# A change to a kernel

A Trainium2 kernel in raw Bass. Each change is traced through the code before it is run; then its result is given, and at the end why.

## The inputs

From the reference program:

~~~python
D_MODEL = 1024
BATCH = 1
SEQ = 256
DEPTH = 2
HEAD_DIM = 64
NA_HEADS = 8
GQA_Q_HEADS = 8
GQA_KV_HEADS = 2
GRID_W = 64
NA_WIN_ROWS = 8
NA_WIN_COLS = 16
SWA_WINDOW = 128
SWA_BLOCK = 128
ROPE_THETA = 10000.0
PEER_HEADS = 8
PEER_N_KEYS = 128
PEER_N_EXPERTS = PEER_N_KEYS * PEER_N_KEYS
PEER_TOPK = 16
PEER_KEY_DIM = 256
PEER_CHUNK = 128
N_BRANCH = 2
EPS = 1e-6
NA_WIDTH = NA_HEADS * HEAD_DIM
GQA_Q_WIDTH = GQA_Q_HEADS * HEAD_DIM
GQA_KV_WIDTH = GQA_KV_HEADS * HEAD_DIM
IN_SPLITS = (NA_WIDTH, 2 * NA_WIDTH, 3 * NA_WIDTH,
             3 * NA_WIDTH + GQA_Q_WIDTH,
             3 * NA_WIDTH + GQA_Q_WIDTH + GQA_KV_WIDTH,
             3 * NA_WIDTH + GQA_Q_WIDTH + 2 * GQA_KV_WIDTH)
IN_COLS = IN_SPLITS[-1] + N_BRANCH * D_MODEL
CTX_LEN = 256
D_MIX = D_MODEL
W_ATTN = D_MIX // 4
W_FOURIER = D_MIX // 4
W_CONV = D_MIX // 4
W_POOL = D_MIX // 4
N_Q_HEADS = W_ATTN // HEAD_DIM
N_KV_HEADS = 2
Q_PER_KV = N_Q_HEADS // N_KV_HEADS
N_FOURIER_HEADS = 4
def setup_inputs(seed=0):
    out = dict(first_inputs(seed))
    for name, value in second_inputs(seed + 1).items():
        if name != "x":
            out[name + "_2"] = value
    return out
def setup_inputs(seed=0):
    import zlib
    import numpy as np
    out = dict(_drawn_inputs(seed))
    spreads = {}
    factors = {'norm_mix': 6.101,
     'gate_bias': 8.0,
     'qk_norm': 7.759,
     'na_rpb': 3.153,
     'swa_sink': 8.0,
     'norm_ffn': 5.435,
     'g_norm1_2': 5.109,
     'g_norm2_2': 10.591,
     'q_norm_g_2': 8.0,
     'k_norm_g_2': 8.0,
     'conv_dw_b_2': 55.588,
     'conv_ln_g_2': 64.0,
     'conv_ln_b_2': 64.0,
     'pool_scale_2': 7.326}
    for name, (base, spread) in spreads.items():
        noise = np.random.default_rng([zlib.crc32(name.encode()), seed]).standard_normal(out[name].shape)
        drawn = base * np.exp(spread * noise) if base else spread * noise
        out[name] = __import__('jax').numpy.asarray(drawn.astype(out[name].dtype))
    for name, factor in factors.items():
        out[name] = (out[name] * factor).astype(out[name].dtype)
    return out
~~~

## The kernel

This version passes the check below. Parts that the changes do not touch are left out, as marked.

~~~python
import math
from contextlib import ExitStack
import numpy as np
import concourse.bass as bass
from concourse import mybir
FP32 = mybir.dt.float32
U32 = mybir.dt.uint32
ALU = mybir.AluOpType
ACT = mybir.ActivationFunctionType
AX = mybir.AxisListType
P = 128
D = 1024
KD = D // P
T = 256
TT = T // P
DEPTH = 2
EPS = 1e-6
HD = 64
NA_HEADS = 8
GQA_HEADS = 8
GRID_W = 64
GRID_H = T // GRID_W
WIN_ROWS, WIN_COLS = 8, 16
SWA_WINDOW = 128
THETA = 10000.0
KEYS = 128
TOPK = 16
PEER_HEADS = 8
HALVES = 2 * PEER_HEADS
CONV = 31
CONV_PAD = CONV // 2
POOL_WINDOWS = (2, 4, 8, 16)
D_FF = 2816
KF = D_FF // P
N_MOD = 6 * KD
# ... lines 36 to 42 stand in the diff
TM_WIDE = WIDE
MOD_PAD = P // WIDE
MOD_ROUNDS = N_MOD // (WIDE * WIDE)
MOD_STEPS = MOD_ROUNDS * KD
MOD_FIRST, MOD_NORM = (1, 2), (2, 2)
MOD_UNITS = [[u for u in range(N_GATE) if l == 0 or u != 8] for l in range(DEPTH)]
MOD_TURN, MOD_MERGE, MOD_QUERY = 1, 1, 3
MOD_AHEAD = 2
GQA_ORDER = [h for pair in zip(range(4), range(4, 8)) for h in pair]
ATT2_ORDER = [0, 2, 1, 3]
def columns(parts):
    at, out = 0, {}
    for name, n in parts:
        out[name] = (at, n)
        at += n
    return out, at
C1, C1_N = columns([
    ("ones_d", P), ("head_mean", P), ("rot1", P), ("ident", P), ("iota16", TOPK), ("eps", 1), ("cond", 2 * KD)]
    + [(f"{n}{l}", w) for l in range(DEPTH) for n, w in (
        ("b_mod", N_MOD), ("g_mix", KD), ("g_ffn", KD), ("g_qk", 4), ("gate_bias", N_GATE), ("sink", GQA_HEADS),
        ("sub_keys", 2 * KEYS))]
    + [("cos1", 2 * T), ("sin1", 2 * T), ("swa_mask", 2 * T), ("na_mask", 2 * T)])
C1_FIXED = C1["cos1"][0]
C2, C2_N = columns([(f"{n}{l}", w) for l in range(DEPTH) for n, w in (
    ("g1", KD), ("g2", KD), ("g_q", 1), ("g_k", 1), ("dw_w", 2 * CONV), ("dw_b", 2),
    ("ln_g", 2), ("ln_b", 2), ("pool_scale", 2))] + [
    ("ones_c", P), ("dft_d", 2 * P), ("dft_n", 2 * TT * T), ("pool", len(POOL_WINDOWS) * TT * T),
    ("rot2", P), ("cos2", 2 * T), ("sin2", 2 * T)])
C2_VECTORS = C2["ones_c"][0]
C2_CONTEXT = C2["rot2"][0]
KEPT_QUERIES = (1, 2, 3, 4)
TILES_MIX1 = (N_MOD * KD + (N_QK1 + N_V1 + N_GATE) * KD + 2 * KD * 4 + KD * KD
              + (HALVES - 2 * len(KEPT_QUERIES)) * KD)
TILES_MIX2 = (N_FM2 + TM_WIDE) * KD + 4 + 2 + 4 + KD * KD
TILES_FFN2 = 2 * KF * KD + KD * KF
TILES_CONTEXT = (TILES_MIX2, TILES_FFN2 + 2 * KD)
TILES_L2 = (N_FM2 + TM_WIDE) * KD + 4 + 4 + 2 + KD * KD + 2 * KF * KD + KD * KF
def blocks(tiles):
    return -(-tiles // BT)
ENDS = [sum(blocks(TILES_MIX1 + TILES_CONTEXT[m]) for m in range(l + 1)) for l in range(DEPTH)]
N_BLOCKS = -(-sum(blocks(TILES_MIX1 + TILES_CONTEXT[l]) + blocks(TILES_L2) for l in range(DEPTH)) // RING) * RING
# ... lines 84 to 90 stand in the diff
Y_AT = 4
UP_AT = 8
SIDE_AT = 2
DIAGS = 8
CONTEXT_AT = (8, 4)
FFN_AT, FFO_AT = 18, 84
def beside(l, n):
    q, last = divmod(n, GROUP)
    beat = q - CONTEXT_AT[1]
    if l == 0 or last != GROUP - 1 or q % TILE_GROUPS < 2 * Y_AT:
        return False
    return FFO_AT <= beat < FFO_AT + 2 * KD or FFN_AT <= beat < FFO_AT and q % 2 == 1
def last_beside(l, t):
    return max(n for n in range(t * SLOTS, (t + 1) * SLOTS) if beside(l, n))
ON_PE = [[n for n in range(PICKS) if not beside(l, n)] for l in range(DEPTH)]
PLACE = [{n: p for p, n in enumerate(ON_PE[l])} for l in range(DEPTH)]
CONTEXT_FM = (5, 6, 7, 8, 0, 1, 2, 3, 4)
CONTEXT_UNITS = 8
TOKEN_FM = (5, 6, 7, 8, 0, 1, 2, 3, 4)
NORMS_AFTER = 8
TAPS_FIRST = 22
TAPS_BEFORE = {4: 3, 5: 4, 6: 4, 7: 4, 8: 3}
TAPS_THEN = 10
TAPS_LAST = 3
MIX_BEFORE = ("dft", "dft", "pool")
OUT_BESIDE = 4
OUT_BEFORE_PW, OUT_AFTER_PW = {("G1", 2): (2, 3), ("G0", 3): (6,), ("G1", 3): (7,)}, ((0, 1), (4, 5))
MIX_BETWEEN = {("G0", 0): ("dft",), ("G1", 0): ("pool",), ("G0", 1): ("mean",), ("G1", 1): ("four", "four"), ("G0", 2): ("var",),
               ("G1", 2): ("plin", "plin")}
PAIRS_AHEAD = 2
PROBS = 2 * (PAIRS_AHEAD + 1)
def context_items(l):
    beats = {}
    def put(beat, name, n=1):
        beats.setdefault(beat, []).extend([name] * n)
    if l == 0:
        put(2, "cnorm")
        for i in range(N_FM2):
            put(14 + 2 * i, "cfm")
        for j in range(3):
            put(27 + 2 * j, "chn")
        for t in range(TT):
            put(34 + 3 * t, "ctm")
        for u in range(CONTEXT_UNITS):
            put(38 + 3 * u, "cS")
            put(47 + 3 * u, "cT")
            put(51 + 3 * u, "cO")
        for beat, name in ((61, "cmean"), (64, "cdft"), (67, "cdft"), (70, "cpool"), (73, "cdft"), (74, "cpool"),
                           (77, "cfour"), (78, "cfour"), (79, "cplin"), (80, "cplin"), (81, "cvar"),
                           (89, "cpw"), (90, "cpw")):
            put(beat, name)
        for n in range(KD):
            put(94 + 2 * n, "cout")
    else:
        put(2, "cfnorm")
        for j in range(KF):
            put(FFN_AT + 3 * j, "cffn")
            put(FFN_AT + 3 * j + 1, "cffn")
        for n in range(KD):
            put(FFO_AT + 2 * n, "cffo")
        for beat, name in ((107, "cknorm"), (116, "ckey"), (117, "cval"), (120, "ckn")):
            put(beat, name)
    return beats
HEADS_FIRST = 4
LATE_PIECE = 3
def late_query(h):
    return (2 * KD * (h - HEADS_FIRST + 1) - 1) // LATE_PIECE
LATE_COPY = {late_query(h) + 1: h for h in range(HEADS_FIRST, PEER_HEADS)}
LATE_SCORE = {late_query(h) + 2: h for h in range(HEADS_FIRST, PEER_HEADS)}
LATE_END = max(LATE_SCORE)
# ... lines 161 to 167 stand in the diff
        nonlocal at
        table.setdefault(name, []).extend(range(at, at + n))
        at += n
    def attention(name, units, beside=None, layer=None):
        for kind, p in attention_order(units // 2)[PAIRS_AHEAD if beside else 0:]:
            if layer is not None:
                for between in MIX_BETWEEN.get((kind, p), ()):
                    add(f"{between}{layer}")
            if kind in "TO" or kind == "S" and beside:
                add(name + kind, 2)
            elif beside:
                add(beside)
    for l in range(DEPTH):
        for name, n in (("norm", 1), ("qk", 2), ("headnorm", 1), ("qk", 1), ("headnorm", 1), ("qk", 1), ("headnorm", 1),
                        ("qk", 1), ("headnorm", 1), ("qk", 1), ("headnorm", 1), ("attS", 2), ("qk", 1), ("headnorm", 2),
                        ("val", TT), ("attS", 2), ("rot", 2), ("val", 1), ("rot", 1)):
            add("att%dS" % l if name == "attS" else f"{name}{l}", n)
        attention(f"att{l}", N_GATE, f"gate{l}")
        add(f"branch{l}", 8)
        for name, n in (("out", 4), ("fnorm", 1)):
            add(f"{name}{l}", n)
        for name in QUERY_ORDER:
            add(f"{name}{l}")
        context = context_items(l)
        for q in range(GROUPS):
            if q in LATE_SCORE:
                add(f"score{l}")
            if q + 1 in LATE_COPY:
                add(f"query{l}")
            if q == ROWS_AT:
                add(f"rows{l}", 2)
            if q == TILE_GROUPS + UP_AT // GROUP:
                add(f"ytr{l}", 2)
            for name in context.get(q - CONTEXT_AT[l], ()):
                add(name)
        add(f"ytr{l}", 2)
    for l in range(DEPTH):
        for name, n in (("fm", 1), ("norm2_", 1), ("fm", NORMS_AFTER - 1), ("hn2_", 3), ("fm", N_FM2 - NORMS_AFTER),
                        ("tm", TT), ("rot2_", 2)):
            add(f"{name}{l}", n)
        for name in MIX_BEFORE:
            add(f"{name}{l}")
        attention(f"attx{l}", 8, layer=l)
        for name, n in (("pw", 2), ("out2_", KD - OUT_BESIDE), ("ffn", 1), ("fnorm2_", 1),
                        ("ffn", 2 * KF - 1), ("ffo", 8)):
            add(f"{name}{l}", n)
    return table
def attention_order(pairs):
    steps = [("S", p) for p in range(PAIRS_AHEAD)]
    for p in range(pairs):
        steps.append(("G0", p))
        steps.append(("T", p))
        if p + PAIRS_AHEAD < pairs:
            steps.append(("S", p + PAIRS_AHEAD))
        steps.append(("G1", p))
        steps.append(("O", p))
    return steps
ITEMS = item_table()
def program(nc, stream, consts1, consts2, x_in, ctx_in, na_bias, experts, out):
    ctx = ExitStack()
    with ctx:
        def sb(name, shape, dt=FP32):
            return ctx.enter_context(nc.sbuf_tensor(name, shape, dt))
        ring = sb("ring", [P, RING, BT, P])
        x1 = sb("x1", [P, KD, T])
        h1 = sb("h1", [P, KD, T])
        c1 = sb("c1", [P, C1_FIXED])
        lent = sb("lent", [P, C1_N - C1_FIXED])
        xc = sb("xc", [P, KD, T])
        key_c = sb("key_c", [P, DEPTH, T])
        val_c = sb("val_c", [P, DEPTH, TT, P])
        small = sb("small", [P, 4 * 512])
        mx = sb("mx", [P, PROBS, 2])
        neg_mx = sb("neg_mx", [P, PROBS, 2])
        total = sb("total", [P, PROBS, 2])
        sink_e = sb("sink_e", [P, PROBS, 2])
        arena = sb("arena", [P, ARENA])
        work = [ctx.enter_context(nc.psum_tensor(f"work{b}", [P, 512], FP32)) for b in range(4)]
        sc_t = sb("sc_t", [P, KD, MOD_PAD])
        mod_row = sb("mod_row", [P, 2, 512])
# ... lines 248 to 252 left out
        def carve(*shape):
# ... lines 254 to 256 left out
            assert used[0] <= ARENA, used[0]
# ... lines 258 to 282 left out
        rows = carve(ROWS, 2 * D)
# ... lines 284 to 300 left out
        expert = carve(PICKS).bitcast(U32)
        expd = carve(PICKS)
        ssum = carve(HEADS)
        gate = carve(PICKS)
        dot = carve(PICKS)
        gel = carve(PICKS)
# ... lines 307 to 406 left out
        block_full = [sem(f"block_full{s}") for s in range(RING)]
        block_free = [sem(f"block_free{s}") for s in range(RING)]
        rows_full = [sem(f"rows_full{s}") for s in range(ROWS)]
        rows_free = [sem(f"rows_free{s}") for s in range(ROWS)]
# ... lines 411 to 469 left out
        def _(sp):
            sp.dma_start(x1[:, :, :], x_in.rearrange("k p t -> p k t")).then_inc(sem("x_loaded"), 16)
            sp.wait_ge(sem("x_loaded"), 16)
            for s in range(RING):
                sp.dma_start(ring[:, s, :, :].rearrange("p a b -> p (a b)"), stream[s, :, :])\
                  .then_inc(block_full[s], 16)
            with sp.Fori(1, N_BLOCKS // RING) as i:
                for s in range(RING):
                    sp.wait_ge(block_free[s], i)
                    sp.dma_start(ring[:, s, :, :].rearrange("p a b -> p (a b)"),
                                 stream[bass.ds(i * RING + s, 1), :, :].rearrange("a p n -> p (a n)"))\
# ... lines 481 to 485 left out
        def _(pool):
# ... lines 487 to 489 left out
            for l in range(DEPTH):
# ... lines 491 to 514 left out
                for n in range(PICKS):
# ... lines 516 to 519 left out
                    if n == (LATE_END + 1) * GROUP + ROWS:
# ... lines 521 to 525 left out
                    m = l * PICKS + n
                    if m >= ROWS:
                        pool.wait_ge(rows_free[m % ROWS], m // ROWS)
                    pool.indirect_dma_start(rows[:, m % ROWS, :], None, experts[l],
                                            bass.IndirectOffsetOnAxis(ap=expert[:, n:n + 1], axis=0))\
                        .then_inc(rows_full[m % ROWS], 16)
                pool.wait_ge(bank_full, ITEMS["cout" if l == 0 else "cffo"][KD - 1] + 1)
                m = (l + 1) * PICKS - 1
                if l:
                    pool.dma_start(c2[:, 0:C2_VECTORS], consts2[:, 0:C2_VECTORS]).then_inc(sem("c2_loaded"), 16)
                    pool.wait_ge(rows_full[m % ROWS], 16 * (m // ROWS + 1))
# ... lines 537 to 553 left out
        def _(pe):
# ... lines 555 to 563 left out
            def tile():
                b, j = divmod(at[0], BT)
                if j == 0:
                    pe.wait_ge(block_full[b % RING], 16 * (b // RING + 1))
                at[0] += 1
                return ring[:, b % RING, j, :]
            def read(n=1):
                for end in range(at[0] - n + 1, at[0] + 1):
                    if end % BT == 0:
                        b = end // BT - 1
                        late = any(last - RING <= b < last for last in ENDS)
                        (kept if late else owed).append(block_free[b % RING])
            def tiles(n):
                b, j = divmod(at[0], BT)
                assert j + n <= BT
                if j == 0:
                    pe.wait_ge(block_full[b % RING], 16 * (b // RING + 1))
                at[0] += n
                return ring[:, b % RING, j:j + n, :].rearrange("p a b -> p (a b)")
# ... lines 583 to 619 left out
            def sum_of_part(name, part):
                b = bank(name)
                pe.wait_ge(sem("sq_part"), part)
                for i in range(2):
                    mm(b[:, 0:T], k1("ones_d"), sq_part[:, i * T:(i + 1) * T], i == 0, False)
# ... lines 625 to 686 left out
            for l in range(DEPTH):
# ... lines 688 to 712 left out
                sum_of_part(f"norm{l}", 2 * l + 1)
# ... lines 714 to 716 left out
                def head_sums(j):
                    w = 2 * T if j < 6 else T
                    b = bank(f"headnorm{l}", j)
                    pe.wait_ge(sem("sq_head"), 7 * l + j + 1)
                    mm(b[:, 0:w], k1("head_mean"), sq1[:, j, 0:w], inc=bank_full)
                def scores_of(p):
                    pe.wait_ge(sem(f"qk_normed{l}"), 4)
                    score_pair(f"att{l}", units, p)
                def rotate(j):
                    w = 2 * T if j < 2 else T
                    b = bank(f"rot{l}", j)
                    pe.wait_ge(sem(f"qk_normed{l}"), 5 + j)
                    src = qk1[:, 8 + 2 * j:10 + 2 * j, :].rearrange("p a b -> p (a b)")
                    mm(b[:, 0:w], k1("rot1"), src[:, 0:w], inc=bank_full)
                def behind_pair(j):
                    if j:
                        head_sums(j - 1)
                    if j == 5:
                        scores_of(0)
                pairs(f"qk{l}", N_QK1, KD, lambda k: h1[:, k, :], first=f"h_mix{l}", after=behind_pair)
                head_sums(6)
                wide = [bank(f"val{l}", t) for t in range(TT)]
                for k in range(KD):
                    w = tiles(WIDE)
                    for t in range(TT):
                        mm(wide[t][:, :], h1[:, k, t * P:(t + 1) * P], w, k == 0, k == KD - 1,
                           inc=bank_full if k == KD - 1 else None)
                    read(WIDE)
                scores_of(1)
                rotate(0)
                rotate(1)
                b = bank(f"val{l}", TT)
                ws = [tile() for _ in range(KD)]
                for t in range(TT):
                    for k in range(KD):
                        mm(b[:, t * P:(t + 1) * P], h1[:, k, t * P:(t + 1) * P], ws[k], k == 0, k == KD - 1,
                           inc=bank_full if (t == TT - 1 and k == KD - 1) else None)
                read(KD)
                rotate(2)
                attention(f"att{l}", units, prob, prob_t, (f"rotated{l}", 3, f"val{l}", TT),
                          f"gate{l}", mod_beside)
                mod_steps(MOD_TURN)
                copied(pe, f"att{l}O", 15)
                for j in range(4):
                    for half in range(2):
                        b = bank(f"branch{l}", 2 * j + half)
                        for a in range(2):
                            group(b[:, a * T:(a + 1) * T], 4, lambda k: o1[:, 4 * half + k, :], a == 1)
                    if j == 0:
                        mod_turn(0)
                mod_steps(MOD_MERGE)
                mod_turn(1)
                pe.wait_ge(sem("merged"), 4 * (l + 1))
                pairs(f"out{l}", KD, KD, lambda k: merged[:, k, :])
                sk = k1("sub_keys", l)
                def query(h):
                    b = bank(f"query{l}", h - 1)
                    pe.wait_ge(sem(f"query{h}_loaded"), 16 * (l + 1))
                    for half in range(2):
                        for k in range(KD):
                            if h == 1 and half == 0:
                                pe.wait_ge(sem("h_ffn_pool"), l * KD + k + 1)
                            mm(b[:, half * T:(half + 1) * T], kept_tile(h, half, k), h1[:, k, :], k == 0, k == KD - 1,
                               inc=bank_full if (half == 1 and k == KD - 1) else None)
                def score(h):
                    b = bank(f"score{l}", h - 1)
                    copied(pe, f"query{l}", h - 1)
                    for t in range(TT):
                        for half in range(2):
                            i = 2 * t + half
                            mm(b[:, i * KEYS:(i + 1) * KEYS], qp[:, 2 * h + half, t * P:(t + 1) * P],
                               sk[:, half * KEYS:(half + 1) * KEYS], inc=bank_full if i == 3 else None)
                def first_rows():
                    pe.wait_ge(sem("mod_set"), MOD_ROUNDS * (l + 1))
                    for k in range(KD):
                        transpose_to(tok[0][:, k, :], h1[:, k, 0:P], k1("ident"), sem("tok") if k == KD - 1 else None)
                def second_rows():
                    for a in range(2):
                        b = bank(f"rows{l}", a)
                        for i in range(4):
# ... lines 797 to 803 stand in the diff
                    at_diag = PLACE[l][n]
                    pe.wait_ge(sem(f"weighed{l}"), n + 1)
                    pe.wait_ge(rows_full[s], 16 * ((l * PICKS + n) // ROWS + 1))
                    half_done = sem("half_summed") if n == PICKS - 1 else None
                    for a in range(2):
                        mm(y_acc[t][:, a * 512:(a + 1) * 512], diag[:, at_diag % DIAGS, :], up[:, s, a * 512:(a + 1) * 512],
                           j == 0, j == SLOTS - 1 and (l == 0 or t == TT - 1), inc=rows_free[s] if a else half_done)
                def late_queries():
                    for h in range(HEADS_FIRST, PEER_HEADS):
                        b = bank(f"query{l}", h - 1)
                        held = h in KEPT_QUERIES
                        if held:
                            pe.wait_ge(sem(f"query{h}_loaded"), 16 * (l + 1))
                        for half in range(2):
                            for k in range(KD):
                                w = kept_tile(h, half, k) if held else tile()
                                mm(b[:, half * T:(half + 1) * T], w, h1[:, k, :], k == 0, k == KD - 1,
                                   inc=bank_full if (half == 1 and k == KD - 1) else None)
                                if not held:
                                    read()
                                yield
                ahead = at[0]
                assert ahead % BT == 0 and WIDE * WIDE == BT == 2 * KD
                at[0] += MOD_AHEAD * BT
                first_block = at[0] // BT
                ws = [tile() for _ in range(2 * KD)]
                behind = at[0]
                def first_query_raw():
                    sum_of_part(f"fnorm{l}", 2 * l + 2)
                    b = bank(f"q0_{l}", 0)
                    for half in range(2):
                        for k in range(KD):
                            if half == 0:
                                pe.wait_ge(sem("gx"), l * KD + k + 1)
                            mm(b[:, half * P:(half + 1) * P], ws[half * KD + k], gx[:, k, 0:P],
                               k == 0, k == KD - 1, inc=bank_full if (half == 1 and k == KD - 1) else None)
                        if half == 0:
                            sum_of_last(f"fnorm{l}", f"sq_ffn{l}")
                def first_query():
                    b = bank(f"q0_{l}", 1)
                    for half in range(2):
                        for k in range(KD):
                            mm(b[:, half * P:(half + 1) * P], ws[half * KD + k], gx[:, k, P:2 * P],
                               k == 0, k == KD - 1, inc=bank_full if (half == 1 and k == KD - 1) else None)
                def first_score(t):
                    b = bank(f"s0_{l}", t)
                    copied(pe, f"q0_{l}", t)
                    if t:
                        pe.wait_ge(sem("q0_scaled"), l + 1)
                    for half in range(2):
                        mm(b[:, half * KEYS:(half + 1) * KEYS], qp[:, half, t * P:(t + 1) * P],
                           sk[:, half * KEYS:(half + 1) * KEYS], inc=bank_full if half else None)
                first_query_raw()
                at[0] = ahead
                mod_steps(1)
                first_score(0)
                mod_steps(MOD_AHEAD - 1)
                at[0] = behind
                mod_steps(MOD_QUERY - MOD_AHEAD)
                assert mod_at[0] == MOD_STEPS
                first_query()
                owed.append(block_free[first_block % RING])
                mod_turn(2)
                query(1)
                first_score(1)
                first_rows()
                for h in range(2, HEADS_FIRST):
                    query(h)
                    score(h - 1)
                score(HEADS_FIRST - 1)
                late = late_queries()
                def add_side(t):
                    m = l * PICKS + last_beside(l, t)
                    pe.wait_ge(rows_free[m % ROWS], m // ROWS + 1)
                    for a in range(2):
                        mm(y_acc[t][:, a * 512:(a + 1) * 512], k1("ident"), y_side[:, a * 512:(a + 1) * 512],
                           False, t < TT - 1, inc=sem(f"summed{l}") if a else None)
                def add_up(t, a):
                    b = bank(f"ytr{l}", 2 * t + a)
                    pe.wait_ge(sem(f"y_row{l}"), 2 * t + a + 1)
                    if t == TT - 1 and a == 0:
                        owed.append(kept.pop(0))
                    for i in range(4):
                        transpose_to(b[:, i * P:(i + 1) * P], y_row[:, (4 * a + i) * P:(4 * a + i + 1) * P],
                                     k1("ident"), bank_full if i == 3 else owed.pop(0) if owed else None)
                def context_mixers():
                    kc = lambda name: k2(name, view=c2_c)
                    for beat in range(94 + 2 * KD):
                        i, odd = divmod(beat - 14, 2)
                        unit, phase = divmod(beat - 38, 3)
                        if beat == 2:
                            square_sum("cnorm", "sq_c", k1("ones_d"), lambda k: h_c[:, k, :], KD, T, 2)
                        elif 0 <= i < N_FM2 and not odd:
                            group(bank("cfm", i)[:, 0:T], KD, lambda k: h_c[:, k, :], True, ("h_c", 1) if i == 0 else None)
                        elif beat in (27, 29, 31):
                            j = (beat - 27) // 2
                            b = bank("chn", j)
                            pe.wait_ge(sem("sq_head_c"), j + 1)
                            mm(b[:, 0:T], k1("head_mean"), sq_c[:, j, :], inc=bank_full)
                        elif beat in (34, 37):
                            t = (beat - 34) // 3
                            b = bank("ctm", t)
                            if t == 0:
                                ws = [tiles(TM_WIDE) for _ in range(KD)]
                            for k in range(KD):
                                mm(b[:, 0:N_TM2 * P], h_c[:, k, t * P:(t + 1) * P], ws[k][:, 0:N_TM2 * P],
                                   k == 0, k == KD - 1, inc=bank_full if k == KD - 1 else None)
                            if t:
                                read(KD * TM_WIDE)
                        elif 38 <= beat < 75 and phase == 0 and unit < CONTEXT_UNITS + 3:
                            if unit >= 3:
                                u = unit - 3
# ... lines 916 to 1026 left out
                for t in range(TT):
                    if t:
                        pe.wait_ge(sem(f"dotted{l}"), TILE_GROUPS)
                    for j in range(SLOTS):
# ... lines 1031 to 1036 left out
                        if l and n == PICKS - 2 * GROUP:
# ... lines 1038 to 1197 left out
            at_end = N_BLOCKS // RING * 16
            for s in range(RING):
                pe.wait_ge(block_full[s], at_end)
        @block.scalar
        def _(act):
# ... lines 1203 to 1247 left out
            for l in range(DEPTH):
# ... lines 1249 to 1295 left out
                b = A.full(f"fnorm{l}")
                A.free(f(rnorm_f, b[:, 0:T], ACT.Sqrt, bias=k1("eps")), f"fnorm{l}")
# ... lines 1298 to 1317 left out
                def weigh_slots(ns):
                    c = slice(ns[0], ns[-1] + 1)
                    A.step(f(gel[:, c], dot[:, c], ACT.Gelu))
                    for n in ns:
# ... lines 1322 to 1326 left out
                        if place >= DIAGS:
                            m = l * PICKS + ON_PE[l][place - DIAGS]
                            act.wait_ge(rows_free[m % ROWS], m // ROWS + 1)
# ... lines 1330 to 1478 left out
                def sums_out(t, a):
                    m = l * PICKS + (t + 1) * SLOTS - 1
# ... lines 1481 to 1484 left out
                    elif l == 0 or t == TT - 1:
                        act.wait_ge(rows_free[m % ROWS], m // ROWS + 1)
# ... lines 1487 to 1619 left out
        def _(dve):
# ... lines 1621 to 1673 left out
            for l in range(DEPTH):
# ... lines 1675 to 1755 left out
                copied(dve, f"fnorm{l}", 0)
# ... lines 1757 to 1842 left out
                def dots(q):
# ... lines 1844 to 1849 left out
                    for n in range(q * GROUP, (q + 1) * GROUP):
                        m = l * PICKS + n
                        V.need(f"rows_full{m % ROWS}", 16 * (m // ROWS + 1))
                        row = down[:, m % ROWS, :].rearrange("p (k t) -> p k t", t=P)
# ... lines 1854 to 1857 left out
                def add_beside(n):
                    t, j = divmod(n, SLOTS)
                    m = l * PICKS + n
                    V.need(f"weighed{l}", n + 1)
                    V.need(f"rows_full{m % ROWS}", 16 * (m // ROWS + 1))
                    if not any(beside(l, m) for m in range(t * SLOTS, n)):
                        if t:
                            V.full(f"ytr{l}", 2 * t - 1)
                        ins = v.tensor_scalar(y_side, up[:, m % ROWS, :], gel[:, n:n + 1], None, ALU.mult)
                    else:
                        ins = stt(y_side, up[:, m % ROWS, :], gel[:, n:n + 1], y_side, ALU.mult, ALU.add)
                    ins.then_inc(rows_free[m % ROWS], 1)
                    V.need(f"rows_free{m % ROWS}", m // ROWS + 1)
# ... lines 1871 to 2359 left out
~~~

## The check

Each version is built for the chip and then run in the instruction-level simulator with its race detector on. The run must end, and the outputs must be finite and agree with the reference within bounds. A version can fail by a data race, a semaphore race, a deadlock, NaN or inf, wrong values, a read of memory that it has not written, or a refusal by the build. The simulator fills memory that was never written with NaN and refuses most reads of bytes that still belong to an earlier tile.

## Change 1, to the kernel above

~~~diff
--- before.py
+++ after.py
@@ -36,7 +36,7 @@
 SCALE = HD ** -0.5
 MASKED = -1e30
 BT = 16
-RING = 4
+RING = 3
 N_QK1, N_V1, N_GATE = 13, 5, 2 * KD
 N_FM2, N_TM2 = 9, 3
 WIDE = 4
@@ -84,7 +84,7 @@
 SLOTS = PEER_HEADS * TOPK
 PICKS = TT * SLOTS
 HEADS = TT * PEER_HEADS
-ROWS = 8
+ROWS = 9
 GROUP = 2
 GROUPS = PICKS // GROUP
 TILE_GROUPS = SLOTS // GROUP
@@ -161,7 +161,7 @@
 ROWS_AT = late_query(PEER_HEADS - 1)
 RANKED = (0, 3)
 QUERY_ORDER = ["q0_", "s0_", "q0_", "query", "s0_"] + ["query", "score"] * (HEADS_FIRST - 2) + ["score"]
-ARENA = 30960
+ARENA = 33008
 def item_table():
     at, table = 0, {}
     def add(name, n=1):
@@ -797,7 +797,7 @@
                             transpose_to(b[:, i * P:(i + 1) * P], h1[:, 4 * a + i, P:2 * P], k1("ident"),
                                          bank_full if i == 3 else None)
                 def slot(n):
-                    if PICKS - 4 <= n < PICKS - 1:
+                    if PICKS - RING <= n < PICKS - 1:
                         owed.append(kept.pop(0))
                     t, j = divmod(n, SLOTS)
                     s = (l * PICKS + n) % ROWS
~~~

### Trace

1. The diff, hunk by hunk.
- `RING = 3`: shrinks `ring` by one slot of BT*P*4 = 8192 bytes per partition, drops one `block_full`/`block_free` pair, and alters `N_BLOCKS` and the `late` window.
- `ROWS = 9`: gives `rows` one more slot, adds one `rows_full`/`rows_free` pair, and changes every `m % ROWS`.
- `ARENA = 33008`: adds 2048 fp32 elements.
- `slot(n)`: the range becomes `PICKS - RING <= n < PICKS - 1`.

2. Does space still fit? `ring` loses 8192 bytes per partition; the arena gains 2048*4 = 8192, exactly one `rows` slot of 2*D elements. The sum does not move.

3. Does the block count close? TILES_MIX1 = 384+272+64+64+64 = 848, or 53 blocks. Layer 0 with context has 1026 tiles, 65 blocks; layer 1 has 1392, 87 blocks. Each TILES_L2 is 706, 45 blocks. The sum is 242, rounded to 243 instead of 244. SP runs 81 rounds of 3 and the tail wait is 81*16, so the counts agree.

4. Are withheld frees all returned? ENDS = [65, 152], so blocks 62, 63, 64 and 149, 150, 151 go into `kept`. `slot` pops at n = 253 and 254, and `add_up` pops once at t = 1, a = 0. Three entries meet three pops; formerly four met four.

5. Does ROWS = 9 hold? Pick m = 8 now uses slot 8 without waiting. Pick m = 9 waits `rows_free[0] >= 1`, given by n = 0's `inc=rows_free[s] if a`. Pick m = 256 uses slot 4 and waits for 28; its earlier picks 4, 13, ..., 247 number 28. The last, m = 511, uses slot 7 and waits for 56. PE, ACT and DVE waits use the same `m // ROWS` formula. This ring is consistent.

6. Context token weights: cfm consumes 72 tiles, so `ws = [tiles(TM_WIDE) for _ in range(KD)]` covers relative tiles 72..103, which lie in blocks 4, 5 and 6. All three stay unread until t = 1. Block 6 needs block 3's slot. Block 3 ends with tile 63, and cfm 8's matmuls at beat 30 follow its read, before beat 34. Three slots suffice provided that free leaves on those matmuls.

7. Query look-ahead: `ahead = at[0]` is asserted to be a block boundary. Call its block B. `at[0] += MOD_AHEAD * BT` skips B and B+1, and `ws = [tile() ...]` immediately executes `pe.wait_ge(block_full[b % RING], ...)` for B+2. B and B+1 are consumed only afterwards, by `mod_steps`. With three slots, B+2 occupies the slot of B-1, so SP first waits for `block_free` from B-1. With four slots it took B-2's slot.

8. Has PE already issued B-1's free? B-1 ends with the last tile of `pairs(f"out{l}", ...)`. `read` only appends `block_free[...]` to `owed`; it emits no instruction. An owed increment must ride on a later PE instruction: `add_up` shows it, with `bank_full if i == 3 else owed.pop(0) if owed else None`. The printed loops call `read()` after the matmul, and a group's final matmul already carries `bank_full`. Between the `out` pairs and the `ws` wait stand only `sk`, function definitions, the assertion and arithmetic, with no PE instruction. The bodies of `pairs` and `mm` are left out, so the exact attachment on out's last matmul is not visible.

9. Running layer 0 by that pattern: PE issues out's last matmul with `bank_full`; B-1's free sits in `owed`. PE then waits for B+2. SP has loaded B and B+1 and waits for B-1's `block_free`. The first matmul that could carry it is in `first_query_raw` (`sum_of_part`), behind PE's own wait. PE waits for SP and SP for PE. With RING = 4, B-2's free could ride on matmuls of the last out block, so the same wait was met.

10. Weighing: the counts, space, `kept` and rows all balance. The look-ahead needs B, B+1 and B+2 resident plus one block whose free is still owed, four slots in all. Timing cannot relieve the cycle, since it follows PE's instruction order. It would be avoided only if an unprinted helper issued the free before PE's wait, against the visible pattern. The forecast is a deadlock in layer 0 at the first query.

Verdict before the run: it deadlocks (chance of passing: 14 in 100).

### Result

The version deadlocked.

~~~text
DeadlockException: Deadlock detected!
simulate(): machine quiescent with 7 timeline(s) still parked — deadlock:
  Core 0: SP waits for PE, PE waits for SP.
  The program has branches, so an instruction said to be still to come may never run.
  Core 0: SP is stuck at I-20607 (FusedRegOps, just before kernel.py:479): block_free0 (Sem103) is 15 and must be >= 16. PE I-3245 (Matmult, kernel.py:558) would add 1, but comes 1 instruction after I-3244, where PE is stuck; 65 more instructions would add to it.
  Core 0: PE is stuck at I-3244 (EventSemaphore, just before kernel.py:558): block_full0 (Sem100) is 256 and must be >= 272. SP I-69 (DMACopy, kernel.py:479) adds 16 on each pass of its loop, and SP is stuck in that loop at I-20607.
  Core 0: PL is stuck at I-107 (EventSemaphore, just before kernel.py:509): rnorm_f (Sem141) is 0 and must be >= 1. DVE I-15132 (Reciprocal, kernel.py:1757) would add 1, but DVE is stuck at it; 1 more instruction would add to it.
  Core 0: ACT is stuck at I-10105 (Activation, kernel.py:1297): bank_full (Sem124) is 97 and must be >= 98. PE I-3266 (Matmult, kernel.py:558) would add 1, but comes 13 instructions after I-3244, where PE is stuck; 469 more instructions would add to it.
  Core 0: DVE is stuck at I-15132 (Reciprocal, kernel.py:1757): bank_free1 (Sem126) is 24 and must be >= 25. ACT I-10105 (Activation, kernel.py:1297) would add 1, but ACT is stuck at it; 117 more instructions would add to it.
~~~

## Trying a fix

Steps 7 to 9 found it. With B = 46, PE I-3244 wants block 48, `block_full0` 272 against 256. SP I-20607 wants block 45's free, `block_free0` 16 against 15, which rides on I-3245. A repair can issue that matmul before the wait.

~~~diff
--- before.py
+++ after.py
@@ -827,8 +827,9 @@
                 at[0] += MOD_AHEAD * BT
                 first_block = at[0] // BT
-                ws = [tile() for _ in range(2 * KD)]
-                behind = at[0]
+                ws = []
+                behind = at[0] + 2 * KD
                 def first_query_raw():
                     sum_of_part(f"fnorm{l}", 2 * l + 2)
+                    ws.extend([tile() for _ in range(2 * KD)])
                     b = bank(f"q0_{l}", 0)
                     for half in range(2):
~~~

`sum_of_part` uses no streamed tile, and its matmuls carry the owed free, so SP can load block 48 before PE waits for it. `at[0]` still stands at `first_block * BT` then, and `behind` keeps its value. No count or space changes. The risk is a later place, in left-out context or second-layer code, that also needs four blocks; the printed 72 to 103 span needs three. Chance of passing: 77 in 100.

The patched version passed the check.

The pass confirms that issuing `sum_of_part` ahead of the `tile()` wait ends the cycle in both layers, and that no later place in this program needs a fourth slot; the patched version was not run on a chip. The patch cures the fault. All lines of the change stay, and only the wait for the look-ahead block moves behind `sum_of_part`, which reads no streamed tile. The printed code shows no other place to mend.

## Why change 1 failed

The rule comes from the code: `read` emits nothing, so a free in `owed` needs a later PE instruction to carry it, and that instruction has to precede any PE wait that depends on the free. Before the change, four slots gave block B+2 the slot of B-2, which was freed earlier. A chip would likely hang too (not run), since both queues wait on semaphores that only the other can advance.

The trace in hindsight. Steps 7 to 9 decided it, and they hold.

Step 8 rested on the left-out bodies of `pairs` and `mm`. The result settles that doubt, since the increment rides on the first matmul after the wait rather than on the last matmul of `out`. Step 6 left a condition on cfm 8's matmuls; the patched version passed with `RING = 3` kept, which shows that three slots suffice there in the simulator.

To carry over. When a weight ring shrinks, count at each look-ahead the blocks held unread plus any block whose free is only queued for a later instruction. Check that an instruction able to carry that free is issued before the wait that needs its slot.
